# A change to a kernel

A Trainium2 kernel in raw Bass. Each change is traced through the code before it is run; then its result is given, and at the end why.

## The inputs

From the reference program:

~~~python
D_MODEL = 1024
BATCH = 1
SEQ = 2048
DEPTH = 2
GRID_W = 64
CTX_LEN = 256
N_EVEN = (DEPTH + 1) // 2
N_ODD = DEPTH // 2
EPS = 1e-6
GLA_HEADS = 4
GLA_DK = 64
GLA_DV = 128
GLA_GATE_RANK = 16
GLA_TAU = 16.0
GLA_CHUNK = 64
MLA_HEADS = 4
MLA_Q_RANK = 256
MLA_KV_RANK = 128
MLA_NOPE = 128
MLA_ROPE = 64
MLA_V = 128
ROPE_BASE = 10000.0
Q_BLOCK = 128
FOURIER_GROUPS = 4
FOURIER_GW = D_MODEL // FOURIER_GROUPS
D_FF = 2816
N_EXPERTS = 8
TOP_K = 2
D_FF_EXPERT = 3584
IN_SPLITS = (GLA_HEADS * GLA_DK, GLA_HEADS * GLA_DK, GLA_HEADS * GLA_DV, GLA_GATE_RANK, GLA_GATE_RANK,
             GLA_HEADS * GLA_DV, MLA_Q_RANK, MLA_KV_RANK, MLA_ROPE)
D_IN = (2 * GLA_HEADS * GLA_DK + 2 * GLA_HEADS * GLA_DV + 2 * GLA_GATE_RANK
        + MLA_Q_RANK + MLA_KV_RANK + MLA_ROPE)
MIX_WIDTH = GLA_HEADS * GLA_DV + MLA_HEADS * MLA_V
kernel_name = "hybrid_gla_mla_fnet_moe_dit"
~~~

The reference program's inputs, by name, type and shape:

~~~text
x: float32 [1, 2048, 1024]
c: float32 [1, 1024]
ctx: float32 [1, 256, 1024]
c_ctx: float32 [1024]
w_mod: float32 [2, 1024, 6144]
b_mod: float32 [2, 6144]
g_mix_pre: float32 [2, 1024]
g_mix_post: float32 [2, 1024]
g_ffn_pre: float32 [2, 1024]
g_ffn_post: float32 [2, 1024]
e_w_in: float32 [1, 1024, 2016]
e_w_gate_f: float32 [1, 16, 256]
e_b_gate_f: float32 [1, 256]
e_w_gate_b: float32 [1, 16, 256]
e_b_gate_b: float32 [1, 256]
e_gla_norm: float32 [1, 128]
e_q_norm: float32 [1, 256]
e_w_uq: float32 [1, 256, 768]
e_kv_norm: float32 [1, 128]
e_w_ukv: float32 [1, 128, 1024]
e_w_o: float32 [1, 1024, 1024]
e_w1: float32 [1, 1024, 2816]
e_w3: float32 [1, 1024, 2816]
e_w2: float32 [1, 2816, 1024]
o_w_o: float32 [1, 1024, 1024]
o_w_router: float32 [1, 1024, 8]
o_w1: float32 [1, 8, 1024, 3584]
o_w3: float32 [1, 8, 1024, 3584]
o_w2: float32 [1, 8, 3584, 1024]
~~~

## The kernel

This version passes the check below. Parts that the changes do not touch are left out, as marked.

~~~python
from contextlib import ExitStack
import numpy as np
import concourse.bass as bass
from concourse import mybir
F32 = mybir.dt.float32
U32 = mybir.dt.uint32
I32 = mybir.dt.int32
ALU = mybir.AluOpType
ACT = mybir.ActivationFunctionType
AXX = mybir.AxisListType.X
P = 128
BANK = 512
# ... lines 13 to 16 left out
NT = SEQ // P
# ... lines 18 to 23 left out
QR, KVR, ROPE, NOPE = 256, 128, 64, 128
# ... lines 25 to 43 left out
    def psum(self, name, shape, dt=F32):
# ... lines 45 to 53 left out
def enter(nc, cc, w_mod, b_mod, g_mix_pre, g_ffn_pre, g_mix_post, g_ffn_post, src, w, dst, ident_d, cols_d, gate_d):
    NB = 4
    blocks = [(b * BANK, min(D_IN, (b + 1) * BANK)) for b in range(NB)]
    WIDE = 4 * BANK
    RING = 5
# ... lines 59 to 64 left out
    with ExitStack() as ctx:
# ... lines 66 to 78 left out
        ident = m.sbuf("ident", [P, P])
# ... lines 80 to 95 left out
        x_in = [m.sem(f"x_in{s}") for s in range(2)]
# ... lines 97 to 101 left out
        squared, rooted, inverted, xn_done, tr_done = (m.sem(n) for n in ("squared", "rooted", "inverted", "xn_done", "tr_done"))
# ... lines 103 to 110 left out
        def _(sp):
# ... lines 112 to 123 left out
            sp.dma_start(ident[:, :], ident_d).then_inc(small_in, 16)
# ... lines 125 to 129 left out
            for n in range(2):
                sp.dma_start(X[:, n], rows(src, n)).then_inc(x_in[n], 16)
# ... lines 132 to 143 left out
            for n in range(NA):
                if n + 2 < NA:
                    sp.wait_ge(xn_done, n + 1)
                    sp.dma_start(X[:, n % 2], rows(src, n + 2)).then_inc(x_in[n % 2], 16)
# ... lines 148 to 170 left out
        def _(pe):
            pe.wait_ge(small_in, 64)
            nc.tensor.transpose(psX[:, 0:2 * KD], cin[:, :], ident[0:2 * KD, 0:2 * KD])
            nc.tensor.transpose(psX[:, 2 * KD:6 * KD], vec[:, :], ident[0:4 * KD, 0:4 * KD]).then_inc(t_done, 1)
# ... lines 175 to 210 left out
            def transposes(n):
# ... lines 212 to 217 left out
                last.then_inc(tr_done, 1)
# ... lines 219 to 244 left out
        def _(act):
# ... lines 246 to 248 left out
            def norm(n):
                act.wait_ge(x_in[n % 2], 16 * (n // 2 + 1))
                if n >= 2:
                    act.wait_ge(tr_done, n - 1)
# ... lines 253 to 255 left out
            def front(n):
                c = 1 if n < NC else 0
                act.wait_ge(tr_done, n + 1)
# ... lines 259 to 293 left out
        def _(dve):
# ... lines 295 to 308 left out
            def columns(grp):
# ... lines 310 to 321 left out
                if q:
                    if grp == 1:
                        dve.wait_ge(post_in, 16 * 8)
                    for j in range(2):
                        at = 32 * (2 * (q - 1) + j)
# ... lines 327 to 333 left out
            def front(n):
                c = 1 if n < NC else 0
                dve.wait_ge(tr_done, n + 1)
# ... lines 337 to 377 left out
def dense(nc, mix_d, w_o, x0_d, gate0, cols, w1, w3, w2, gate1, x1_d, x2_d, ident_d, HX, clear):
    F = w1.shape[2]
    FW = 2 * P
    FC = F // FW
    NB = SEQ // BANK
    TB = BANK // P
    HB = BANK // 2
    HK = KD // 2
    N = FC * NB
    RING = 3
    WRING = 3
    PAIRS = TB // 2
    LOW = 7
    PER = PAIRS * LOW
# ... lines 392 to 396 left out
    with ExitStack() as ctx:
        m = Memory(nc, ctx, "de")
        BIG = m.sbuf("big", [P, NT, D])
        TX = m.sbuf("tx", [P, 3, HK * HB])
# ... lines 401 to 406 left out
        ident = m.sbuf("ident", [P, P])
        mod = m.sbuf("mod", [P, 2, KD])
# ... lines 409 to 414 left out
        HM = [BIG[:, 10 + s].rearrange("p (k n) -> p k n", k=KD) for s in range(2)]
# ... lines 416 to 427 left out
        const_in, ident_in, g1_in, eps_set = (m.sem(n) for n in ("const_in", "ident_in", "g1_in", "eps_set"))
# ... lines 429 to 458 left out
        def plain(n):
            return n % FC == FC - 1
# ... lines 461 to 480 left out
        def _(sp):
# ... lines 482 to 505 left out
            def load_x1(t):
                if t == NT - 1:
                    sp.wait_ge(prod_done, PROD * 2 * N)
# ... lines 509 to 515 left out
            sp.dma_start(ident[:, :], ident_d).then_inc(ident_in, 16)
# ... lines 517 to 522 left out
            sp.dma_start(mod[:, :, :], cols).then_inc(const_in, 16)
# ... lines 524 to 562 left out
        def _(pe):
# ... lines 564 to 594 left out
            def up(u):
# ... lines 596 to 601 left out
                if u % (2 * FC) == 0:
                    pe.wait_ge(ht_a, min(TB * (p + 1), NT))
                    pe.wait_ge(ht_v, min(TB * (p + 1), NT))
# ... lines 605 to 633 left out
            def down(n):
# ... lines 635 to 644 left out
                if plain(n):
                    pe.wait_ge(a_done, MULT * (n + 1))
                    for j in range(2 * TB):
# ... lines 648 to 671 left out
            for n in range(1, N):
# ... lines 673 to 675 left out
            down(N - 1)
        @block.scalar
        def _(act):
            act.wait_ge(eps_set, 1)
            def take_mix(n):
# ... lines 681 to 683 left out
                nc.scalar.activation(HM[n % 2][:, 4:8], PS[:, 1].rearrange("p (k n) -> p k n", k=4), ACT.Copy).then_inc(hm_a, 1)
# ... lines 685 to 697 left out
            def modulate(n):
                act.wait_ge(xt_done, n + 1)
                act.wait_ge(const_in, 32)
                for k in range(4, 8):
                    last = nc.scalar.activation(XT[n // TB][:, k, n % TB * P:(n % TB + 1) * P], PS[:, turn_bank(n) + 1, (k - 4) * P:(k - 3) * P],
                                                ACT.Identity, bias=mod[:, 0, k:k + 1], scale=mod[:, 1, k:k + 1])
# ... lines 704 to 719 left out
            def norm_y(t):
                act.wait_ge(y_added, whole((t // TB + 1) * FC) - 2 * TB + 2 * (t % TB) + 2)
                if t:
                    act.wait_ge(sq_y, t)
                    act.wait_ge(sq_x, max(0, t - 1))
                nc.scalar.activation(junk, YA[:, t], ACT.Square, accum_out=stat[:, 1, 0, t:t + 1]).then_inc(sq_y, 1)
                act.wait_ge(sq_y, t + 1)
                nc.scalar.activation(stat[:, 1, 1, t:t + 1], stat[:, 1, 0, t:t + 1], ACT.Sqrt, bias=eps[:, 0:1], scale=1.0 / D).then_inc(root_y, 1)
            def norm_x(t):
                act.wait_ge(summed, t + 1)
                nc.scalar.activation(junk, rx(t), ACT.Square, accum_out=stat[:, 1, 3, t:t + 1]).then_inc(sq_x, 1)
                act.wait_ge(sq_x, t + 1)
                nc.scalar.activation(stat[:, 1, 4, t:t + 1], stat[:, 1, 3, t:t + 1], ACT.Sqrt, bias=eps[:, 0:1], scale=1.0 / D).then_inc(root_x, 1)
# ... lines 733 to 742 left out
            for n in range(N):
# ... lines 744 to 749 left out
                if t is not None:
                    norm_x(t)
                keep(2 * n + 1)
# ... lines 753 to 763 stand in the diff
            def take_mix(n):
                dve.wait_ge(mt_done, n + 1)
                if n >= 2:
                    dve.wait_ge(o_done, n - 1)
                nc.vector.tensor_copy(HM[n % 2][:, 0:4], PS[:, 0].rearrange("p (k n) -> p k n", k=4)).then_inc(hm_v, 1)
# ... lines 769 to 784 left out
            def modulate(n):
                dve.wait_ge(xt_done, n + 1)
                for k in range(4):
                    last = nc.vector.tensor_scalar(XT[n // TB][:, k, n % TB * P:(n % TB + 1) * P], PS[:, turn_bank(n), k * P:(k + 1) * P],
                                                   mod[:, 1, k:k + 1], mod[:, 0, k:k + 1], ALU.mult, ALU.add)
                last.then_inc(ht_v, 1)
            def token_sum(p, q):
                if q == 0:
                    dve.wait_ge(ht_a, TB * (p + 1))
                    dve.wait_ge(ht_v, TB * (p + 1))
# ... lines 795 to 803 left out
            def combine(u):
                n, w = u // 2, u % 2
                T, S = TMP[:, w], TMP[:, 0]
                following = (u + 1) // (2 * FC) if (u + 1) % (2 * FC) == 0 and u + 1 < 2 * N else None
# ... lines 808 to 844 left out
                product(P4)
                nc.vector.tensor_tensor(T[:, 2], T[:, 2], PS[:, 3, 0:HB], ALU.subtract).then_inc(comb, 1)
                if w:
                    made(C21)
# ... lines 849 to 857 stand in the diff
                        out, old = YA[:, p * TB + j // 2, j % 2 * BANK:(j % 2 + 1) * BANK], ACC[j // 4 * LOW + 1 + j % 4]
                        if j % 4 == 0:
                            dve.wait_ge(y_whole, 4 * (p * PAIRS + j // 4 + 1))
                    else:
                        out = old = ACC[j]
                    if c == 0:
                        if p and j == 0:
                            dve.wait_ge(y_whole, 4 * PAIRS * p)
                        nc.vector.tensor_copy(out, PS[:, 4 + i % 4]).then_inc(y_added, 1)
                    else:
                        nc.vector.tensor_tensor(out, PS[:, 4 + i % 4], old, ALU.add).then_inc(y_added, 1)
            def add_x(t):
                dve.wait_ge(root_y, t + 1)
                nc.vector.reciprocal(stat[:, 1, 2, t:t + 1], stat[:, 1, 1, t:t + 1]).then_inc(inv_y, 1)
                dve.wait_ge(inv_y, t + 1)
                nc.vector.scalar_tensor_tensor(YA[:, t], YA[:, t], stat[:, 1, 2, t:t + 1], G[:, :], ALU.mult, ALU.mult).then_inc(scaled, 1)
                dve.wait_ge(scaled, t + 1)
                dve.wait_ge(x1_in[t % RING], 16 * (t // RING + 1))
                nc.vector.tensor_tensor(rx(t), rx(t), YA[:, t], ALU.add).then_inc(summed, 1)
            def norm_x(t):
                dve.wait_ge(root_x, t + 1)
                nc.vector.reciprocal(stat[:, 1, 5, t:t + 1], stat[:, 1, 4, t:t + 1]).then_inc(inv_x, 1)
                dve.wait_ge(inv_x, t + 1)
                nc.vector.tensor_scalar(YA[:, t], rx(t), stat[:, 1, 5, t:t + 1], None, ALU.mult).then_inc(normed, 1)
            take_mix(0)
            for n in range(NT):
# ... lines 884 to 888 left out
                if n == TB:
# ... lines 890 to 892 left out
            for n in range(N):
# ... lines 894 to 900 left out
                    dve.wait_ge(g1_in, 16)
                t = settled_beside(n, 1)
                if t is not None:
                    add_x(t)
# ... lines 905 to 916 stand in the diff
            pool.memset(ZERO[:, :], 0.0).then_inc(zero_set, 1)
            pool.wait_ge(zero_set, 1)
            def weight_sums(u):
# ... lines 920 to 959 left out
            for n in range(N):
                if n + 1 < N:
                    weight_sums(2 * n + 2)
                if plain(n):
                    for r in range(PAIRS):
                        pool.wait_ge(y_added, whole(n) - PER + (r + 1) * LOW)
# ... lines 966 to 969 left out
                if n + 1 < N:
# ... lines 971 to 975 left out
def mla_prepare(nc, proj_d, q_norm, kv_norm, rope_tok, ident_d, ckvT, krT, ckv, cqT):
    W = D_IN - COL_CQ
    KV, KR = COL_CKV - COL_CQ, COL_KR - COL_CQ
    RING = 4
    with ExitStack() as ctx:
# ... lines 981 to 983 left out
        N = m.sbuf("n", [P, 2, QR])
# ... lines 985 to 990 left out
        ident = m.sbuf("ident", [P, P])
# ... lines 992 to 996 left out
        const_in, rt_in, eps_set = m.sem("const_in"), m.sem("rt_in"), m.sem("eps_set")
        x_in = [m.sem(f"x_in{s}") for s in range(RING)]
        squared, rooted, inverted, parts = (m.sem(n) for n in ("squared", "rooted", "inverted", "parts"))
        ready, tr_done, out_a, out_v = (m.sem(n) for n in ("ready", "tr_done", "out_a", "out_v"))
        block = ctx.enter_context(nc.Block())
        @block.sync
        def _(sp):
            def load(n):
# ... lines 1005 to 1007 left out
                sp.dma_start(X[:, n % RING], rows(proj_d[:, COL_CQ:D_IN], n)).then_inc(x_in[n % RING], 16)
            load(0)
            sp.dma_start(ident[:, :], ident_d).then_inc(const_in, 16)
# ... lines 1011 to 1017 left out
        def _(act):
            act.wait_ge(const_in, 48)
            act.wait_ge(eps_set, 1)
            def square(n):
                x = X[:, n % RING]
                act.wait_ge(x_in[n % RING], 16 * (n // RING + 1))
# ... lines 1024 to 1028 left out
            def take(n):
                act.wait_ge(tr_done, n + 1)
                for k in range(2):
                    nc.scalar.activation(cqT[:, k, n * P:(n + 1) * P], psT[:, n % 2, k * P:(k + 1) * P], ACT.Copy, scale=qn[:, k:k + 1])
                nc.scalar.activation(krT[:, n * P:(n + 1) * P], psR[:, n % 2, 0:P], ACT.Copy).then_inc(out_a, 1)
            square(0)
            square(1)
            for n in range(NA):
                if n + 2 < NA:
                    square(n + 2)
                take(n)
        @block.vector
        def _(dve):
            nc.vector.memset(eps[:, :], EPS).then_inc(eps_set, 1)
            dve.wait_ge(const_in, 48)
            def normalise(n):
# ... lines 1045 to 1050 left out
                if n >= 2:
                    dve.wait_ge(tr_done, n - 1)
# ... lines 1053 to 1064 left out
            def take(n):
                dve.wait_ge(tr_done, n + 1)
                nc.vector.tensor_copy(ckvT[:, n * P:(n + 1) * P], psK[:, n % 2, 0:P]).then_inc(out_v, 1)
# ... lines 1068 to 1073 left out
        def _(pe):
            pe.wait_ge(const_in, 48)
            for n in range(NA):
# ... lines 1077 to 1084 left out
                nc.tensor.transpose(psR[:, s, 0:P], RD[:, s].rearrange("p a n -> p (a n)"), ident[:, :]).then_inc(tr_done, 1)
def mla_attend(nc, w_uqT, w_uq_rope, w_ukT, w_ukv, rope_feat, ident_d, ckvT, krT, ckv, cqT, mix_d, w2_d, wt_d):
# ... lines 1087 to 1092 left out
    NB = SEQ // BANK
# ... lines 1094 to 1096 left out
    RING = 3
    HB = BANK // 2
    FC = w2_d.shape[1] // (2 * P)
    PIECES = NE * FC * 2
    PER_T = PIECES // NT
    with ExitStack() as ctx:
# ... lines 1103 to 1108 left out
        ident = m.sbuf("ident", [P, P])
# ... lines 1110 to 1125 left out
        key_in, const_in = m.sem("key_in"), m.sem("const_in")
# ... lines 1127 to 1149 left out
        def _(sp):
# ... lines 1151 to 1155 left out
            sp.dma_start(ident[:, :], ident_d).then_inc(const_in, 16)
# ... lines 1157 to 1197 left out
        def _(pe):
# ... lines 1199 to 1235 left out
            def rotary(u, c):
                t, h = u // HEADS, u % HEADS
                a, z = chunks[c]
                half = slice(c % 2 * ROPE, (c % 2 + 1) * ROPE)
                nc.tensor.matmul(ps[:, c, 0:z - a], QRA[half, h, t * P:(t + 1) * P], krT[half, a:z], start=False, stop=True).then_inc(s_done, 1)
# ... lines 1241 to 1365 left out
def gla(nc, proj_d, w_gate, b_gate, cum_d, rest_d, mask_d, ident_d, g, mix_d):
# ... lines 1367 to 1379 left out
    with ExitStack() as ctx:
# ... lines 1381 to 1400 left out
        ident = m.sbuf("ident", [P, P])
# ... lines 1402 to 1410 left out
        first_in, const_in, gates_in, mask_in, gain_in = (m.sem(n) for n in ("first_in", "const_in", "gates_in", "mask_in", "gain_in"))
        wg_zeroed, zeroed, ones_set = (m.sem(n) for n in ("wg_zeroed", "zeroed", "ones_set"))
        x_in = [m.sem(f"x_in{s}") for s in range(2)]
# ... lines 1414 to 1430 left out
        def _(sp):
            sp.dma_start(ident[:, :], ident_d).then_inc(first_in, 16)
# ... lines 1433 to 1440 left out
            for t in range(NA):
# ... lines 1442 to 1444 left out
                sp.dma_start(X[:, t % 2], rows(proj_d[:, COL_Q:COL_V], t)).then_inc(x_in[t % 2], 16)
# ... lines 1446 to 1575 left out
        def _(act):
# ... lines 1577 to 1594 left out
            def take(t):
                act.wait_ge(ds_done, t + 1)
                b = slot_b(2 * t)
                nc.scalar.activation(S[0:C, 2 * t:2 * t + 2].rearrange("p c h v -> p c (h v)"), psS[0:C, :], ACT.Copy)
                nc.scalar.activation(S[C:P, b:b + 2].rearrange("p c h v -> p c (h v)"), psS[C:P, :], ACT.Copy).then_inc(ds_out, 1)
# ... lines 1600 to 1626 left out
        def _(dve):
# ... lines 1628 to 1644 left out
            def scale(t):
                dve.wait_ge(x_in[t % 2], 16 * (t // 2 + 1))
# ... lines 1647 to 1702 left out
            def add(i):
                ps, o = psS if i % 2 else psT, O[:, backward[i] - NC]
                dve.wait_ge(outer_done, i + 1)
                nc.vector.tensor_tensor(o, o, ps[:, 0], ALU.add).then_inc(summed, 1)
# ... lines 1707 to 1734 left out
        def _(pool):
# ... lines 1736 to 1738 left out
            for t in range(NA):
                pool.wait_ge(x_in[t % 2], 16 * (t // 2 + 1))
# ... lines 1741 to 1757 left out
def fourier(nc, HX, tw1_d, tw2_d, dft_d, alt_d, wa_d, wb_d, x_d, order_d, gate, cols_mix, cols, w_router, iota_d, tri_d, ones_d, rows_d, level_d, x_out, xs_d,
# ... lines 1759 to 1763 left out
    BLOCKS = (ROWS_A, ROWS_B, ROWS_C)
    TILES = [(b, t) for b, n in enumerate(BLOCKS) for t in range(n // P)]
    MIRROR = [not (b == 1 and t >= 2) for b, t in TILES]
    FIRST = [sum(2 if r else 1 for r in MIRROR[:i]) for i in range(len(TILES) + 1)]
    with ExitStack() as ctx:
# ... lines 1769 to 1781 left out
        ident = m.sbuf("ident", [P, P])
        mod = m.sbuf("mod", [P, 2, KD])
# ... lines 1784 to 1822 left out
        w_in, const_in, tw2_in, set_up = (m.sem(n) for n in ("w_in", "const_in", "tw2_in", "set_up"))
# ... lines 1824 to 1829 left out
        x_in = [m.software_sem(f"x_in{s}") for s in range(4)]
        sq_y, root_y, inv_y, scaled, summed = (m.sem(n) for n in ("sq_y", "root_y", "inv_y", "scaled", "summed"))
        sq_x, root_x, inv_x, normed, tr_done, ht_a, ht_v = (m.sem(n) for n in ("sq_x", "root_x", "inv_x", "normed", "tr_done", "ht_a", "ht_v"))
        x_stored = [m.sem(f"x_stored{s}") for s in range(4)]
        route_in, l_done, routed, r_done, pos_made, step, total_done, gate_exp, counts_made, gap_made, reached, segs_done, edges_set, turned, past_set, list_done = (
# ... lines 1835 to 1843 left out
        def _(sp):
# ... lines 1845 to 1853 left out
            sp.dma_start(ident[:, :], ident_d).then_inc(const_in, 16)
            sp.dma_start(G[:, :], gate.rearrange("(a n) -> a n", a=1).to_broadcast([P, D])).then_inc(const_in, 16)
            sp.dma_start(mod[:, :, :], cols).then_inc(const_in, 16)
# ... lines 1857 to 1871 left out
        def _(pool):
            pool.wait_ge(const_in, 96)
            pool.wait_ge(f_done, PA)
            def gather(o):
                for i in range(FIRST[o], FIRST[o + 1]):
# ... lines 1877 to 1879 left out
                    pool.indirect_dma_start(out=X[i % 4], out_offset=None, in_=x_d,
                                            in_offset=bass.IndirectOffsetOnAxis(ap=ORD[:, i:i + 1], axis=0)).then_inc(x_in[i % 4], 16)
# ... lines 1882 to 1899 left out
        def _(pe):
# ... lines 1901 to 1918 left out
            def first(ch):
                cs = slice(ch * P, (ch + 1) * P)
                pe.wait_ge(fold, FOLDS * (ch + 1))
                for r in range(2):
                    at = 2 - 2 * r
# ... lines 1924 to 1975 left out
            def transposes(i):
# ... lines 1977 to 1982 left out
                last.then_inc(tr_done, 1)
            def logits(o):
                pe.wait_ge(ht_a, FIRST[o + 1])
                pe.wait_ge(ht_v, FIRST[o + 1])
# ... lines 1987 to 2049 left out
            nc.tensor.transpose(psU[0:SEGS, 0, 1, 1:2], DIF[:, :], ident[0:1, 0:1]).then_inc(turned, 1)
# ... lines 2051 to 2055 left out
        def _(act):
# ... lines 2057 to 2059 left out
            def take(ch, at, n_rows, bank):
                act.wait_ge(f_done, seen[0] + 1)
                seen[0] += 1
                nc.scalar.activation(PQ[:, ch, :, at:at + n_rows], psA[:, bank % 2, 0:2 * n_rows].rearrange("p (c n) -> p c n", c=2),
                                     ACT.Copy, scale=modm[:, 1, ch:ch + 1]).then_inc(f_out, 1)
# ... lines 2065 to 2075 left out
            def norms(o):
                for i in range(FIRST[o], FIRST[o + 1]):
                    act.wait_ge(y_made, 2 * o + 2)
                    if i:
                        act.wait_ge(sq_y, i)
                        act.wait_ge(sq_x, max(0, FIRST[o]))
# ... lines 2082 to 2089 left out
            def modulate(o):
                for i in range(FIRST[o], FIRST[o + 1]):
                    act.wait_ge(tr_done, i + 1)
# ... lines 2093 to 2127 left out
        def _(dve):
# ... lines 2129 to 2133 left out
            half = 0.5 ** 0.5
# ... lines 2135 to 2192 left out
            def norms(o):
                for i in range(FIRST[o], FIRST[o + 1]):
# ... lines 2195 to 2199 left out
                    dve.wait_ge(x_in[i % 4], 16 * (i // 4 + 1))
# ... lines 2201 to 2207 left out
            def modulate(i, o):
                dve.wait_ge(tr_done, i + 1)
# ... lines 2210 to 2220 left out
            def route(o):
                tiles = list(range(FIRST[o], FIRST[o + 1]))
# ... lines 2223 to 2313 left out
            for t, h in enumerate(HALVES):
# ... lines 2315 to 2320 left out
            dve.wait_ge(turned, 1)
# ... lines 2322 to 2334 left out
HALVES = (128, 144, 176, 224)
NS = len(HALVES)
# ... lines 2337 to 2345 left out
def job_table():
    sizes = [2 * h // UNIT for h in HALVES]
# ... lines 2348 to 2357 left out
def finish(nc, ys_d, POS, GK, x_d, order_d, gate, out):
    DEPTH = 6
    with ExitStack() as ctx:
# ... lines 2361 to 2368 left out
        const_in, order_in, eps_set = m.sem("const_in"), m.sem("order_in"), m.sem("eps_set")
        y_in = [m.software_sem(f"y_in{s}") for s in range(DEPTH)]
        x_in = [m.sem(f"x_in{s}") for s in range(DEPTH)]
# ... lines 2372 to 2376 left out
        def _(sp):
            sp.dma_start(ORD[:, :], order_d).then_inc(order_in, 16)
            sp.dma_start(G[:, :], gate.rearrange("(a n) -> a n", a=1).to_broadcast([P, D])).then_inc(const_in, 16)
            for t in range(NT):
                if t >= DEPTH:
                    sp.wait_ge(stored[t % DEPTH], 16 * (t // DEPTH))
                sp.dma_start(X[:, t % DEPTH], rows(x_d, t)).then_inc(x_in[t % DEPTH], 16)
        @block.gpsimd
        def _(pool):
            def gather(t):
                if t >= DEPTH:
                    pool.wait_ge(summed, t - DEPTH + 1)
                for k in range(2):
                    pool.indirect_dma_start(out=Y[:, t % DEPTH, k], out_offset=None, in_=ys_d,
                                            in_offset=bass.IndirectOffsetOnAxis(ap=POS[:, k, t:t + 1], axis=0)).then_inc(y_in[t % DEPTH], 16)
# ... lines 2392 to 2394 left out
            for t in range(NT):
                pool.wait_ge(summed, t + 1)
                pool.indirect_dma_start(out=out, out_offset=bass.IndirectOffsetOnAxis(ap=ORD[:, t:t + 1], axis=0),
# ... lines 2398 to 2417 left out
        def _(dve):
# ... lines 2419 to 2425 left out
            for t in range(NT):
# ... lines 2427 to 2434 left out
                dve.wait_ge(x_in[s], 16 * (t // DEPTH + 1))
                nc.vector.tensor_tensor(X[:, s], X[:, s], Y[:, s, 1], ALU.add).then_inc(summed, 1)
def experts(nc, xs_d, cols, ident_d, w1, w3, w2, wt, CT, GG, GK, ys_d):
    F = w1.shape[2]
    FW = 2 * P
    FC = F // FW
# ... lines 2441 to 2446 stand in the diff
    with ExitStack() as ctx:
        m = Memory(nc, ctx, "ex")
        XT = m.sbuf("xt", [P, 2, KD, TILES * P])
        TX = m.sbuf("tx", [P, 2, 4, HK, HM])
        X = m.sbuf("x", [P, TILES, D])
        ident = m.sbuf("ident", [P, P])
        mod = m.sbuf("mod", [P, 2, KD])
# ... lines 2454 to 2462 left out
        TMP = m.sbuf("tmp", [P, 2, 4, HM])
        A = m.sbuf("a", [P, 2, 2 * HM])
        PS = m.psum("ps", [P, 8, BANK])
        const_in, share, share_made = (m.sem(n) for n in ("const_in", "share", "share_made"))
        passed_sp, passed_pool, passed_act, passed_pe, passed_dve = (m.sem(n) for n in ("passed_sp", "passed_pool", "passed_act", "passed_pe", "passed_dve"))
        w1_in, w3_in, w2_in = ([m.sem(f"{n}{s}") for s in range(2)] for n in ("w1_in", "w3_in", "w2_in"))
        x_in, tr_done, half_a, half_v, t_made = (m.sem(n) for n in ("x_in", "tr_done", "half_a", "half_v", "t_made"))
# ... lines 2470 to 2475 left out
        y_done, y_added = ([m.sem(f"{n}{t}") for t in range(len(HALVES))] for n in ("y_done", "y_added"))
# ... lines 2477 to 2489 left out
        def listed(eng, what, j, most):
            return eng.value_load(CT[0:1, what, bass.ds(j, 1)], min_val=0, max_val=most)
# ... lines 2492 to 2495 left out
        def side(eng, j):
            return eng.snap((j & 1).with_bounds(min_val=0, max_val=1))
        def quarter(W, s, i, j):
# ... lines 2499 to 2506 stand in the diff
            wtv = wt.rearrange("e f p q n -> e f p q n")
# ... lines 2508 to 2521 stand in the diff
                sp.dma_start(W3[:, s], pick(w3v, e, s)).then_inc(w3_in[s], 16)
                load_low(e, s, s)
            for t, h in enumerate(HALVES):
                n, ahead = sized(sp, t)
                per, job = counts(h)
                with sp.Fori(0, n) as i:
                    j = sp.snap((i + ahead).with_bounds(min_val=0, max_val=JOBS))
                    e = listed(sp, 1, j, NE - 1)
                    def lifted(f, w):
                        sp.wait_ge(prod["p3"], (j * FC + f) * 2 + w + 3)
                        sp.sem_inc(passed_sp, 1)
                    def lowered(f):
                        sp.wait_ge(y_added[t], i * job + (f + 1) * per + 1)
                        sp.sem_inc(passed_sp, 1)
                    def at(f):
                        return sp.snap(f.with_bounds(min_val=2, max_val=FC - 1))
                    def replace(f, s, up, f_up, low, f_low):
                        lifted(f, 0)
                        sp.dma_start(W1[:, s], pick(w1v, up, f_up)).then_inc(w1_in[s], 16)
# ... lines 2541 to 2544 left out
                        sp.dma_start(W3[:, s], pick(w3v, up, f_up)).then_inc(w3_in[s], 16)
                    sp.wait_ge(tr_done, j * (2 * TILES) + 2 * TILES)
                    sp.sem_inc(passed_sp, 1)
                    load_x(sp.snap((j + 1).with_bounds(min_val=1, max_val=JOBS)))
                    replace(0, 0, e, 2, None, None)
                    with sp.Fori(0, (FC - 4) // 2) as q:
                        for s in range(2):
                            f = q * 2 + (s + 1)
                            replace(f, 1 - s, e, at(f + 2), e, at(f + 1))
# ... lines 2554 to 2559 left out
                    sp.sem_inc(passed_sp, 1)
                    y0 = sp.snap(((j & 1) * YW).with_bounds(min_val=0, max_val=YW))
                    wide = [p for p in outs(h) if p[0] == 1 and p[3] == 0]
                    tails = [p for p in outs(h) if p[0] > 1]
                    pieces = 2 + len(wide) + len(tails)
                    for r in range(2):
                        at_r = sp.snap((row + r * P).with_bounds(min_val=0, max_val=ROWS_END + r * P))
                        if pieces == 2:
                            for c in range(2):
                                sp.dma_start(ys_d[bass.ds(at_r, P), c * BANK:(c + 1) * BANK], YO[:, r, c]).then_inc(stored, 16)
                        else:
                            sp.dma_start(ys_d[bass.ds(at_r, P), :], YO[:, r].rearrange("p c n -> p (c n)")).then_inc(stored, 16)
                    for c, r0, rows_n, c0, width, place in wide:
                        at_r = sp.snap((row + r0).with_bounds(min_val=0, max_val=ROWS_END + r0))
                        sp.dma_start(ys_d[bass.ds(at_r, P), :], YA[:, bass.ds(y0 + place, D)]).then_inc(stored, 16)
                    for g, r0, rows_n, c0, width, place in tails:
                        at_r = sp.snap((row + r0).with_bounds(min_val=0, max_val=ROWS_END + r0))
                        view = ys_d[bass.ds(at_r, rows_n), :].rearrange("t (g n) -> g t n", g=g)
                        for c in range(2 if pieces == 3 else 1):
                            some = g // 2 if pieces == 3 else g
                            sp.dma_start(view[c * some:(c + 1) * some], YA[c * some * rows_n:(c + 1) * some * rows_n, bass.ds(y0 + place, width)]).then_inc(stored, 16)
                    load_low(after, 1, 1)
                    sp.wait_ge(stored, j * 64 + 64)
                    sp.sem_inc(y_free, 1)
            n, ahead = sized(sp, len(HALVES) - 1)
            for s in range(2):
                for w, per_pair in ((w1_in, 16), (w3_in, 16), (w2_in, 32)):
                    sp.wait_ge(w[s], (n + ahead) * (per_pair * FC // 2) + per_pair)
                    sp.sem_inc(passed_sp, 1)
            sp.wait_ge(x_in, (n + ahead) * (16 * TILES) + 16 * TILES)
            sp.sem_inc(passed_sp, 1)
        @block.gpsimd
        def _(pool):
# ... lines 2593 to 2634 left out
            pool.sem_inc(c_made, 1)
            for w in range(2):
                weight_sums(w, 0, w, 0)
            for t, h in enumerate(HALVES):
# ... lines 2639 to 2652 left out
                            step(q * 2 + s, 1 - s, j * (FC // 2) + (q + s))
                    for f in range(FC - 2, FC):
                        step(f, 1 - f % 2, j * (FC // 2) + (f + 1) // 2)
        @block.tensor
# ... lines 2657 to 2663 stand in the diff
                    pe.wait_ge(x_in, 16 * TILES)
                else:
                    pe.wait_ge(x_in, j * (16 * TILES) + 16 * TILES)
# ... lines 2667 to 2675 stand in the diff
                if t:
                    pe.wait_ge(y_added[t - 1], n * job + 1)
                    pe.sem_inc(passed_pe, 1)
                n, ahead = sized(pe, t)
                parts = outs(h)
                per, job = counts(h)
                with pe.Fori(0, n) as i:
                    j = pe.snap((i + ahead).with_bounds(min_val=0, max_val=JOBS))
                    at = side(pe, j)
                    def tokens(a, b):
                        return [XT[:, bass.ds(at, 1), a * HK + k, b * h:(b + 1) * h].rearrange("p a n -> p (a n)") for k in range(HK)]
                    def token_sum(q):
                        return [TX[:, bass.ds(at, 1), q, k, 0:h].rearrange("p a n -> p (a n)") for k in range(HK)]
                    def up(g, s, w, hooks):
# ... lines 2690 to 2703 left out
                        if hooks:
                            half_turn(hooks[2 * w], j + 1)
# ... lines 2706 to 2714 left out
                        if hooks:
                            half_turn(hooks[2 * w + 1], j + 1)
# ... lines 2717 to 2719 left out
                    def lower(f, s, pair):
                        plain = isinstance(f, int) and f == FC - 1
# ... lines 2722 to 2726 left out
                        if plain:
# ... lines 2728 to 2739 left out
                        for o, products in enumerate(whole):
                            at_o = bank(o)
                            if plain:
# ... lines 2743 to 2756 left out
                    def chunk(f, s, n, hooks=()):
                        g = pe.snap((j * FC + f).with_bounds(min_val=0, max_val=JOBS * FC))
                        for w in range(2):
                            pe.wait_ge((w1_in, w3_in)[w][s], pairs(n) * 16 + 16)
                            pe.sem_inc(passed_pe, 1)
# ... lines 2762 to 2769 left out
                    for f in range(FC - 4, FC):
                        chunk(f, f % 2, f // 2, hooks=TURNS.get(f, ()))
                    lower(FC - 1, (FC - 1) % 2, pairs((FC - 1) // 2))
# ... lines 2773 to 2788 stand in the diff
                    j = act.snap((i + ahead).with_bounds(min_val=0, max_val=JOBS))
                    other = act.snap(((j + 1) & 1).with_bounds(min_val=0, max_val=1))
                    def keep(g, w):
# ... lines 2792 to 2805 left out
                    def chunk(f, hooks=()):
# ... lines 2807 to 2811 left out
                        if hooks:
                            take(hooks[1], j + 1, other)
                        silu(g, "c12", 1)
                        keep(g, 1)
                        if hooks:
                            take(hooks[3], j + 1, other)
# ... lines 2818 to 2822 left out
        def _(dve):
            dve.sem_inc(comb["c21"], 1)
            dve.sem_inc(comb["c22"], 1)
            dve.sem_inc(comb["c12"], 1)
            dve.sem_inc(a_first, 1)
            dve.sem_inc(a_second, 1)
# ... lines 2829 to 2856 stand in the diff
                        last = nc.vector.tensor_tensor(out(0, k), quarter(0, 1, k), quarter(0, 0, k), ALU.subtract)
# ... lines 2858 to 2863 stand in the diff
                            dve.wait_ge(a_part, j * 2 + 1)
                        last = nc.vector.tensor_tensor(out(1, k), quarter(1, 1, k), out(0, k), ALU.subtract)
                        if k == HK - 1:
                            last.then_inc(a_part, 1)
                    else:
                        if k == 0:
                            dve.wait_ge(a_part, j * 2 + 2)
                        last = nc.vector.tensor_tensor(out(3, k), out(1, k), quarter(1, 0, k), ALU.subtract)
# ... lines 2872 to 2879 stand in the diff
                    made(part)
            nc.vector.reciprocal(GK[:, 0], GG[:, 2]).then_inc(share, 1)
            dve.wait_ge(share, 1)
            nc.vector.tensor_tensor(GK[:, 1], GG[:, 1], GK[:, 0], ALU.mult).then_inc(share_made, 1)
            dve.wait_ge(share_made, 1)
            dve.sem_inc(y_free, 2)
            for t, h in enumerate(HALVES):
# ... lines 2887 to 2889 left out
                with dve.Fori(0, n) as i:
# ... lines 2891 to 2893 left out
                    def combine(g, w, hooks):
# ... lines 2895 to 2913 left out
                        if hooks:
                            half = hooks[2 * w]
                            take(half, j + 1, other)
# ... lines 2917 to 2937 left out
                    def add(f, step=None):
                        first, plain = isinstance(f, int) and f == 0, isinstance(f, int) and f == FC - 1
                        whole = 4 if plain else LOW
                        if step is not None:
                            following = dve.snap((j + 1).with_bounds(min_val=1, max_val=JOBS))
                            parts_made = sum_parts(following, other, step)
                        if first:
                            dve.wait_ge(c_made, j * 4 + 1)
                            dve.wait_ge(y_free, j + 1)
                        done = i * job + f * per
                        for o in range(whole + len(parts)):
                            dve.wait_ge(y_done[t], done + (o + 1))
                            if o < whole:
                                width = BANK
                                out = YO[:, o // 2, o % 2] if plain else YM[:, o]
                                if plain:
                                    dve.wait_ge(c_made, j * 4 + (o + 2))
                            else:
                                cols_n, r0, rows_n, c0, width, place = parts[o - whole]
                                out = YA[:, bass.ds(y0 + place, width)]
                            new = PS[:, 4 + o % 3, 0:width]
                            if first:
                                nc.vector.tensor_copy(out, new).then_inc(y_added[t], 1)
                            else:
                                nc.vector.tensor_tensor(out, new, out, ALU.add).then_inc(y_added[t], 1)
                            if step is not None:
                                for part in range(8 * o // per, 8 * (o + 1) // per):
                                    parts_made(part)
# ... lines 2966 to 2978 left out
def build(nc, a, out):
    def scratch(name, shape):
        return nc.dram_tensor(name, shape, F32).ap()
    cols = scratch("cols", [2, 2, P, 2, 2, KD])
# ... lines 2983 to 2990 left out
    ident = a["ident"]
    enter(nc, a["cc"], a["w_mod"], a["b_mod"], a["g_mix_pre"], a["g_ffn_pre"], a["g_mix_post"], a["g_ffn_post"], a["xall"], a["e_w_in"], proj,
          ident, cols, gate)
    gla(nc, proj, (a["e_w_gate_f"], a["e_w_gate_b"]), (a["e_b_gate_f"], a["e_b_gate_b"]), (a["cum_f"], a["cum_b"]),
        (a["rest_f"], a["rest_b"]), a["mask"], ident, a["e_gla_norm"], mix)
    with ExitStack() as ctx:
# ... lines 2997 to 2999 left out
        mla_prepare(nc, proj, a["q_norm"], a["e_kv_norm"], a["rope_tok"], ident, ckvT, krT, ckv, cqT)
        mla_attend(nc, a["w_uqT"], a["w_uq_rope"], a["w_ukT"], a["e_w_ukv"], a["rope_feat"], ident, ckvT, krT, ckv, cqT, mix, a["o_w2"], wt)
    with ExitStack() as ctx:
# ... lines 3003 to 3006 left out
        with ExitStack() as inner:
            HX = Memory(nc, inner, "hx").sbuf("h", [P, NT, D])
            dense(nc, mix, a["e_w_o"], x[0], gate[0, 0], cols[0, 1, :, 0], a["e_w1"], a["e_w3"], a["e_w2"], gate[0, 1], x[1], x[2], ident, HX,
# ... lines 3010 to 3015 left out
def constants():
# ... lines 3017 to 3024 left out
    taken = np.cumsum(jobs * sizes, 0) - jobs * sizes
# ... lines 3026 to 3031 left out
    half = ROPE // 2
# ... lines 3033 to 3043 left out
    for d, upto, after in (("f", j <= i, j > i), ("b", j >= i, j < i)):
# ... lines 3045 to 3077 left out
def kernel(**inputs):
# ... lines 3079 to 3092 left out
    turned = rope[:, :, swap]
# ... lines 3094 to 3110 left out
~~~

## The check

Each version is built for the chip and then run in the instruction-level simulator with its race detector on. The run must end, and the outputs must be finite and agree with the reference within bounds. A version can fail by a data race, a semaphore race, a deadlock, NaN or inf, wrong values, a read of memory that it has not written, or a refusal by the build. The simulator fills memory that was never written with NaN and refuses most reads of bytes that still belong to an earlier tile. The race detector takes semaphore waits and drains, with what follows from them, as order. Queue order serves between TensorE's matmuls and transposes, except in the row-tile case below; on another engine it does not order a compute instruction's write after an earlier compute instruction's read, whatever the distance. It also counts as data races, when nothing orders them, two engines on one PSUM bank and 32-partition quadrant, reads included; two matmuls from different row tiles of one tiling mode into one bank and quadrant; and two Pool instructions in which different Q7 cores both read or both write the same 16 partitions, the cores being counted from each operand's start partition. A wait on an engine's compute instruction covers its earlier compute instructions. Most reads of SBUF or PSUM bytes last written under another tensor's name are refused, padding included.

## Change 1, to the kernel above

~~~diff
--- before.py
+++ after.py
@@ -753,11 +753,14 @@
                 t = settled_beside(n, 0)
                 if t is not None:
                     norm_y(t)
-            norm_y(NT - TB)
-            for t in range(NT - TB, NT):
-                if t + 1 < NT:
-                    norm_y(t + 1)
-                norm_x(t)
+            norm_y(NT - 4)
+            norm_y(NT - 3)
+            norm_x(NT - 4)
+            norm_y(NT - 2)
+            norm_x(NT - 3)
+            norm_y(NT - 1)
+            norm_x(NT - 2)
+            norm_x(NT - 1)
         @block.vector
         def _(dve):
             nc.vector.memset(eps[:, :], EPS).then_inc(eps_set, 1)
@@ -849,9 +852,9 @@
                     hidden(4, 1, 0, 2, T[:, 2])
                 if following:
                     token_sum(following, 3)
-            def add(n):
+            def add(n, some=None):
                 c, p = n % FC, n // FC
-                for j in range(2 * TB if plain(n) else PER):
+                for j in some or range(2 * TB if plain(n) else PER):
                     i = whole(n) + j
                     dve.wait_ge(y_done, i + 1)
                     if plain(n):
@@ -905,12 +908,17 @@
                 t = settled_beside(n, 2)
                 if t is not None:
                     norm_x(t)
-            add(N - 1)
-            add_x(NT - TB)
-            for t in range(NT - TB, NT):
-                if t + 1 < NT:
-                    add_x(t + 1)
-                norm_x(t)
+            add(N - 1, range(0, 4))
+            add_x(NT - 4)
+            add(N - 1, range(4, 6))
+            add_x(NT - 3)
+            add(N - 1, range(6, 8))
+            norm_x(NT - 4)
+            add_x(NT - 2)
+            norm_x(NT - 3)
+            add_x(NT - 1)
+            norm_x(NT - 2)
+            norm_x(NT - 1)
             dve.wait_ge(normed, NT)
         @block.gpsimd
         def _(pool):
@@ -2441,6 +2449,7 @@
     HK = KD // 2
     HM = max(HALVES)
     TILES = -(-2 * HM // P)
+    FIRST = 2 * HALVES[0] // P
     LOW = 7
     YW = (2 * HM - 2 * P) * D // P
     TURNS = {FC - 4: tuple(range(TILES)), FC - 3: tuple(range(TILES, 2 * TILES))}
@@ -2499,8 +2508,6 @@
             return W[:, s, j * HK:(j + 1) * HK, i * P:(i + 1) * P]
         @block.sync
         def _(sp):
-            sp.dma_start(ident[:, :], ident_d).then_inc(const_in, 16)
-            sp.dma_start(mod[:, :, :], cols).then_inc(const_in, 16)
             w1v = w1.rearrange("e (k p) (f n) -> e f p k n", p=P, n=FW)
             w3v = w3.rearrange("e (k p) (f n) -> e f p k n", p=P, n=FW)
             w2v = w2.rearrange("e (f h p) n -> e f p h n", p=P, h=2)
@@ -2508,14 +2515,17 @@
             def pick(view, e, f):
                 at = slice(f, f + 1) if isinstance(f, int) else bass.ds(f, 1)
                 return view[bass.ds(e, 1), at].rearrange("a b p k n -> p (a b k) n")
-            def load_x(j):
+            def load_x(j, tiles=TILES):
                 row = listed(sp, 0, j, ROWS_END)
-                for t in range(TILES):
+                for t in range(tiles):
                     sp.dma_start(X[:, t], xs_d[bass.ds(sp.snap((row + t * P).with_bounds(min_val=0, max_val=ROWS_END + t * P)), P), :]).then_inc(x_in, 16)
             def load_low(e, f, s):
                 sp.dma_start(W2[:, s], pick(w2v, e, f)).then_inc(w2_in[s], 16)
                 sp.dma_start(WT[:, s], pick(wtv, e, f)).then_inc(w2_in[s], 16)
-            load_x(0)
+            load_x(0, FIRST)
+            sp.sem_inc(x_in, 16 * (TILES - FIRST))
+            sp.dma_start(ident[:, :], ident_d).then_inc(const_in, 16)
+            sp.dma_start(mod[:, :, :], cols).then_inc(const_in, 16)
             e = listed(sp, 1, 0, NE - 1)
             for s in range(2):
                 sp.dma_start(W1[:, s], pick(w1v, e, s)).then_inc(w1_in[s], 16)
@@ -2657,7 +2667,7 @@
         def _(pe):
             pe.sem_inc(prod["p3"], 2)
             pe.wait_ge(const_in, 32)
-            def half_turn(x, j):
+            def half_turn(x, j, turned=1):
                 t, c = x // 2, x % 2
                 bank = x if isinstance(j, int) else 7
                 if isinstance(j, int):
@@ -2667,9 +2677,9 @@
                     pe.wait_ge(half_a if c == 0 else half_v, j * TILES + (t if c == 0 else t + 1))
                 for k in range(4):
                     last = nc.tensor.transpose(PS[:, bank, k * P:(k + 1) * P], X[:, t, (4 * c + k) * P:(4 * c + k + 1) * P], ident[:, :])
-                last.then_inc(tr_done, 1)
-            for x in range(2 * TILES):
-                half_turn(x, 0)
+                last.then_inc(tr_done, turned)
+            for x in range(2 * FIRST):
+                half_turn(x, 0, 1 + 2 * (TILES - FIRST) if x == 2 * FIRST - 1 else 1)
             pe.wait_ge(half_v, TILES)
             pe.sem_inc(passed_pe, 1)
             for t, h in enumerate(HALVES):
@@ -2773,16 +2783,16 @@
         @block.scalar
         def _(act):
             act.wait_ge(const_in, 32)
-            def take(x, j, at):
+            def take(x, j, at, taken=1):
                 t, bank = x // 2, x if isinstance(j, int) else 7
                 act.wait_ge(tr_done, x + 1 if isinstance(j, int) else j * (2 * TILES) + x + 1)
                 for k in range(4, 8):
                     out = XT[:, at if isinstance(at, slice) else bass.ds(at, 1), k, t * P:(t + 1) * P].rearrange("p a n -> p (a n)")
                     last = nc.scalar.activation(out, PS[:, bank, (k - 4) * P:(k - 3) * P], ACT.Identity,
                                                 bias=mod[:, 0, k:k + 1], scale=mod[:, 1, k:k + 1])
-                last.then_inc(half_a, 1)
-            for x in range(1, 2 * TILES, 2):
-                take(x, 0, slice(0, 1))
+                last.then_inc(half_a, taken)
+            for x in range(1, 2 * FIRST, 2):
+                take(x, 0, slice(0, 1), 1 + TILES - FIRST if x == 2 * FIRST - 1 else 1)
             for t, h in enumerate(HALVES):
                 n, ahead = sized(act, t)
                 with act.Fori(0, n) as i:
@@ -2829,28 +2839,30 @@
             for t in range(len(HALVES)):
                 dve.sem_inc(y_added[t], 1)
             dve.wait_ge(const_in, 32)
-            def take(x, j, at):
+            def take(x, j, at, taken=1):
                 t, bank = x // 2, x if isinstance(j, int) else 7
                 dve.wait_ge(tr_done, x + 1 if isinstance(j, int) else j * (2 * TILES) + x + 1)
                 for k in range(4):
                     out = XT[:, at if isinstance(at, slice) else bass.ds(at, 1), k, t * P:(t + 1) * P].rearrange("p a n -> p (a n)")
                     last = nc.vector.tensor_scalar(out, PS[:, bank, k * P:(k + 1) * P], mod[:, 1, k:k + 1], mod[:, 0, k:k + 1], ALU.mult, ALU.add)
-                last.then_inc(half_v, 1)
+                last.then_inc(half_v, taken)
             def sum_parts(j, at, step):
                 early = isinstance(j, int)
                 half = dve.value_load(CT[0:1, 2, 0:1], min_val=0, max_val=HM) if early else listed(dve, 2, j, HM)
                 pick = at if isinstance(at, slice) else bass.ds(at, 1)
                 tiles = TILES if early else j * TILES + TILES
+                wide = HALVES[0] if early else HM
                 if step == 0:
-                    dve.wait_ge(half_a, tiles)
-                    dve.sem_inc(passed_dve, 1)
                     dve.wait_ge(half_v, tiles)
                     dve.sem_inc(passed_dve, 1)
+                    if not early:
+                        dve.wait_ge(half_a, tiles)
+                        dve.sem_inc(passed_dve, 1)
                 def quarter(a, b, k):
-                    cols_b = bass.ds(half, HM) if b else slice(0, HM)
+                    cols_b = bass.ds(half, wide) if b else slice(0, wide)
                     return XT[:, pick, a * HK + k, cols_b].rearrange("p a n -> p (a n)")
                 def out(q, k):
-                    return TX[:, pick, q, k].rearrange("p a n -> p (a n)")
+                    return TX[:, pick, q, k, 0:wide].rearrange("p a n -> p (a n)")
                 def made(part):
                     k = part % HK
                     if step == 0 and part < HK:
@@ -2858,6 +2870,9 @@
                         if k == HK - 1:
                             last.then_inc(a_part, 1)
                     elif step == 0:
+                        if early and k == 0:
+                            dve.wait_ge(half_a, tiles)
+                            dve.sem_inc(passed_dve, 1)
                         nc.vector.tensor_tensor(out(2, k), quarter(1, 1, k), quarter(0, 1, k), ALU.subtract)
                     elif part < HK:
                         if k == 0:
@@ -2872,8 +2887,8 @@
                         if k == HK - 1:
                             last.then_inc(t_made, 1)
                 return made
-            for x in range(0, 2 * TILES, 2):
-                take(x, 0, slice(0, 1))
+            for x in range(0, 2 * FIRST, 2):
+                take(x, 0, slice(0, 1), 1 + TILES - FIRST if x == 2 * FIRST - 2 else 1)
             for step in range(2):
                 made = sum_parts(0, slice(0, 1), step)
                 for part in range(2 * HK):
~~~

### Trace

1. Inventory, in the diff's order.
- dense, ACT tail: the loop over the last four tiles becomes eight explicit calls (junk, stat, sq_y, sq_x, root_y, root_x).
- dense, `add(n, some=None)`: a subset of j (YA, ACC, banks 4-7, y_done, y_added).
- dense, DVE tail: the last eight adds interleave with add_x and norm_x.
- experts: `FIRST = 2 * HALVES[0] // P`.
- experts, SP: ident and mod move after `load_x(0, FIRST)`; `sp.sem_inc(x_in, 16 * (TILES - FIRST))` is new.
- experts, PE: 2*FIRST half turns, the last with a larger tr_done increment.
- experts, ACT and DVE: fewer first takes, the last with a larger half_a or half_v increment.
- experts, sum_parts: half_v is waited first, half_a later; the early width is HALVES[0]; TX slices are `0:wide`.

2. ACT tail. NT = 16 and TB = 4, so the old loop gave norm_y(12), norm_y(13), norm_x(12), norm_y(14), norm_x(13), norm_y(15), norm_x(14), norm_x(15). The new list is identical, so its waits and junk order do not move.

3. `some or range(...)`: range(0, 4), range(4, 6) and range(6, 8) are non-empty and so truthy. Together they give j = 0..7 once each, in order. For n = 43, `plain(n)` holds, and y_whole is waited at j = 0 and j = 4, both still present. Since c = FC - 1, the copy branch stays unused. y_added counts advance in the same sequence.

4. Does add_x(12) now read YA[:, 12] too early? It needs root_y 13. ACT's norm_y(12) waits `whole((t // TB + 1) * FC) - 2 * TB + 2 * (t % TB) + 2`, the last group's base plus 2, which is j = 0 and 1 complete. For t = 13, 14, 15 the offsets are 4, 6, 8, matching `j // 2`. Read-after-write on DVE is therefore ordered through ACT; queue order is not relied on.

5. Can the DVE tail deadlock? DVE trips:
- adds 0-3, then add_x(12): root_y 13 needs offset 2, met.
- adds 4-5: y_done comes from PE, whose ring of four banks needs earlier adds, already issued. y_whole comes from Pool, which waits only for y_added of the earlier products.
- add_x(13): root_y 14 needs offset 4 and sq_x 12, both before.
- adds 6-7, then norm_x(12): ACT's norm_x(12) needs summed 13, met.
- add_x(14): norm_y(14) needs offset 6 and sq_x 13, met.
- norm_x(13), then add_x(15): offset 8 and sq_x 14, met.
- norm_x(14) and norm_x(15) close it.
The x1 ring has three slots; whatever load_x1's hidden wait is, add_x(13) still precedes norm_x(12), and add_x(15) still follows it, as before. No cycle appears.

6. Does an early norm_x(12) on ACT trample something adds 4-7 need? It writes junk and stat columns, and reads rx(12). norm_y(13) has finished with junk, since `act.wait_ge(sq_y, t + 1)` lies in it. DVE's norm_x(12), which overwrites YA[:, 12], is issued after all eight adds and after root_x 13, which follows summed 13. Adds 4-7 write YA tiles 14 and 15 only. Whether ACC shares storage with rx is in left-out lines.

7. Constants in experts: KD = 8, HK = 4, HM = 224, TILES = ceil(448/128) = 4, FIRST = 2. The half turns fill banks 0-3.
- tr_done after x = 0, 1, 2, 3 reads 1, 2, 3, 8, because the last adds 1 + 2*2 = 5.
- half_a: 1 at x = 1, then 1 + 4 - 2 = 3, total 4.
- half_v: 1 at x = 0, then 3 at x = 2 = 2*FIRST - 2, total 4.
The waits for 1 to 4 on tr_done are met by the right turns: x = 3 waits for 4, reached only by the jump to 8. SP's first wait, 8, and PE's half_v 4 hold. Job 1 starts from the old bases 8, 4 and 4.

8. x_in: two loads give 32 and the sequencer adds 32 at once. PE waits for 64. Could the wait pass before a load lands? Without both loads the sum is at most 63. Could job 1's loads fill in? They are issued after SP's tr_done wait for 8, which follows PE's wait. The total is exact, so no other increments can meet it. The final wait `(n + ahead) * (16 * TILES) + 16 * TILES` keeps its value.

9. Are compute increments of 5 and 3 legal? The Trainium skill states the rule of thumb that compute semaphores go up by 1 and DMA ones by 16. The printed kernel already adds 2 through `dve.sem_inc(y_free, 2)`, but that is a sequencer instruction. An engine-attached increment above 1 is not shown elsewhere in the print; this is a residual build risk, not an established refusal.

10. Does job 0 read beyond what was written? XT side 0 now has columns 0..255 only. PE takes `b * h:(b + 1) * h`, so with h = 128 columns 0..255, and TX `0:h`, so 0..127. sum_parts early reads `slice(0, wide)` and `bass.ds(half, wide)` with wide = 128, columns 0..127 and 128..255 for half = 128. All are written. TX columns 128..223 on side 0 stay unwritten until job 2, which writes the full HM.
The premise is that job 0 has half 128. Jobs run through HALVES in ascending order with j = i + ahead, so this holds if the smallest class has a job. 4096 routed rows over eight experts average 512 each, two jobs of 256 rows, which makes one plausible; the table is left out. If the class had no job, job 0 would read unwritten XT; whether an empty class is given one is in left-out lines.

11. half_a moved. Step 0, parts 0-3, read quarter(0, ...), which is k = 0..3, written by DVE's own take and covered by half_v 4. Part 4 is the first use of quarter(1, ...), k = 4..7, written by ACT; `if early and k == 0` puts the half_a wait directly before it. Step 1 follows in the queue after that wait. passed_dve still gets two increments. In later jobs both waits stay at step 0, swapped.

12. Does PE lose an order it had through DVE? Between the old and the new place of the half_a wait, DVE signals only a_part and passed_dve, and no printed line waits on passed_dve. In the printed lines a_part is waited on only by DVE, so PE's knowledge of ACT's reads of banks 1 and 3 is unchanged.
For job 1, bank 7's first turn waits half_a 4 and its second waits half_v 5, as before.

13. ident and mod: PE, ACT and DVE still wait const_in 32 before use. load_x(0) reads only CT for its row. X tiles 2 and 3 are first read for job 1, after x_in 128, when load_x(1) has filled them.

14. Weighing: no certain fault. The riskiest new access is PE's and DVE's job-0 read of XT, closed by `wide = HALVES[0] if early else HM` and `b * h:(b + 1) * h` when h = 128. Residual doubts are an empty smallest class and the larger engine increments. The forecast is a pass.

Verdict before the run: it passes the check (chance of passing: 84 in 100).

### Result

The version passed the check. It also gave the right result on a Trainium2 chip.

## Why change 1 passed

A near version read memory that it had not written, or went out of bounds:

~~~text
RuntimeError: Attempt to read data for psum tensor ex_ps (id: 18) accessed memory that's potentially conflicting with
  - fo_psA (line 45, 
~~~

From that version to this one (the hunks that bear on the fault; 5 others are left out):

~~~diff
--- before.py
+++ after.py
@@ -2668,5 +2668,5 @@
             pe.sem_inc(prod["p3"], 2)
             pe.wait_ge(const_in, 32)
-            def half_turn(x, j):
+            def half_turn(x, j, turned=1):
                 t, c = x // 2, x % 2
                 bank = x if isinstance(j, int) else 7
@@ -2678,8 +2678,7 @@
                 for k in range(4):
                     last = nc.tensor.transpose(PS[:, bank, k * P:(k + 1) * P], X[:, t, (4 * c + k) * P:(4 * c + k + 1) * P], ident[:, :])
-                last.then_inc(tr_done, 1)
+                last.then_inc(tr_done, turned)
             for x in range(2 * FIRST):
-                half_turn(x, 0)
-            pe.sem_inc(tr_done, 2 * (TILES - FIRST))
+                half_turn(x, 0, 1 + 2 * (TILES - FIRST) if x == 2 * FIRST - 1 else 1)
             pe.wait_ge(half_v, TILES)
             pe.sem_inc(passed_pe, 1)
~~~

The break could come most easily at job 0's first read of PS. Only 2 * FIRST = 4 half turns run, yet job 1 counts tr_done from 2 * TILES = 8, so 4 extra counts must come from somewhere. The takes wait at intermediate values, 1 to 4, and an extra count that arrives early meets them.

This version puts the extras on the last transpose: `1 + 2 * (TILES - FIRST) if x == 2 * FIRST - 1 else 1` gives 5, and tr_done reads 1, 2, 3, 8. The last transpose of each half turn counts when it completes, and the Trainium skill's tensor engine page has them complete in program order, so count x + 1 means bank x is written.

The near version issued `pe.sem_inc(tr_done, 2 * (TILES - FIRST))` behind the loop. By the skill's PSUM page, which decides the case, a sequencer-only instruction waits only for dispatch of earlier ones. The 4 counts could land while transposes were in flight, so a `take` read a bank of `ex_ps` whose bytes still belonged to `fo_psA`, as the message says. Which bank and which reader, the message does not name.

`sp.sem_inc(x_in, 16 * (TILES - FIRST))` is early too, but harmless: the first wait asks for 64, and 32 of those come only from the two loads.

The trace in hindsight. Step 7 decided it: tr_done runs 1, 2, 3, 8, so no take starts before its own turn. It closes the risk by counts and does not spell out that the counts ride on completing instructions; step 9 touches that difference only as a build doubt. The result settles step 9: attached increments of 5 and 3 build and run, on the chip as well. It also lets step 10's case pass for these inputs. Step 10 rested on the left-out job table and an average of 512 rows; step 6 left the storage of ACC and rx open.

To carry over. When a change drops some producing instructions and makes up their semaphore counts, check whether the make-up count is attached to the last producer or issued by the sequencer. For loads issued by SP, as with x_in here, a sequencer count with no wait on those producers before it is safe if every wait it could meet needs the full total and no later increments can fill in.
